# A change to a kernel

A Trainium2 kernel in Tile. Each change is traced through the code before it is run; then its result is given, and at the end why.

## The inputs

From the reference program:

~~~python
D_MODEL = 2048
BATCH = 1
SEQ = 256
DEPTH = 2
CHUNK = 64
EXPAND = 2
D_INNER = EXPAND * D_MODEL
HEAD_DIM = 128
N_HEADS = D_INNER // HEAD_DIM
N_LEFT_CHUNKS = 8
BAND = (N_LEFT_CHUNKS + 1) * CHUNK
REL_CLIP = 256
N_REL = 2 * REL_CLIP + 1
Q_BLOCK = 128
N_A_LAYERS = DEPTH // 2
N_B_LAYERS = DEPTH - N_A_LAYERS
EPS = 1e-6
NEG_INF = -1e30
kernel_name = "yoco_chunked_relbias_forgetting_attn"
_drawn_inputs = setup_inputs
def setup_inputs(seed: int = 0) -> dict:
    key = jax.random.key(seed)
    ks = jax.random.split(key, 16)
    f32 = jnp.float32
    d_scale = D_MODEL ** -0.5
    out_scale = 0.5 * D_INNER ** -0.5
    x = jax.random.normal(ks[0], (BATCH, SEQ, D_MODEL), f32)
    a_norm = 1.0 + 0.02 * jax.random.normal(ks[1], (N_A_LAYERS, D_MODEL), f32)
    a_w_in = d_scale * jax.random.normal(ks[2], (N_A_LAYERS, D_MODEL, 4 * D_INNER), f32)
    a_rel_bias = 0.1 * jax.random.normal(ks[3], (N_A_LAYERS, N_HEADS, N_REL), f32)
    a_w_out = out_scale * jax.random.normal(ks[4], (N_A_LAYERS, D_INNER, D_MODEL), f32)
    kv_norm = 1.0 + 0.02 * jax.random.normal(ks[5], (D_MODEL,), f32)
    kv_w = d_scale * jax.random.normal(ks[6], (D_MODEL, 2 * D_INNER), f32)
    f_w = d_scale * jax.random.normal(ks[7], (D_MODEL, N_HEADS), f32)
    f_b = jnp.linspace(1.0, 5.0, N_HEADS, dtype=f32) + 0.1 * jax.random.normal(ks[8], (N_HEADS,), f32)
    b_norm = 1.0 + 0.02 * jax.random.normal(ks[9], (N_B_LAYERS, D_MODEL), f32)
    b_w_in = d_scale * jax.random.normal(ks[10], (N_B_LAYERS, D_MODEL, 2 * D_INNER), f32)
    b_w_out = out_scale * jax.random.normal(ks[11], (N_B_LAYERS, D_INNER, D_MODEL), f32)
    final_norm = 1.0 + 0.02 * jax.random.normal(ks[12], (D_MODEL,), f32)
    return {"x": x, "a_norm": a_norm, "a_w_in": a_w_in, "a_rel_bias": a_rel_bias,
            "a_w_out": a_w_out, "kv_norm": kv_norm, "kv_w": kv_w, "f_w": f_w,
            "f_b": f_b, "b_norm": b_norm, "b_w_in": b_w_in, "b_w_out": b_w_out,
            "final_norm": final_norm}
def setup_inputs(seed=0):
    import zlib
    import numpy as np
    out = dict(_drawn_inputs(seed))
    spreads = {}
    factors = {'a_norm': 8.0,
     'a_rel_bias': 8.0,
     'kv_norm': 8.0,
     'f_w': 2.932,
     'b_norm': 8.0,
     'final_norm': 2.903}
    for name, (base, spread) in spreads.items():
        noise = np.random.default_rng([zlib.crc32(name.encode()), seed]).standard_normal(out[name].shape)
        drawn = base * np.exp(spread * noise) if base else spread * noise
        out[name] = __import__('jax').numpy.asarray(drawn.astype(out[name].dtype))
    for name, factor in factors.items():
        out[name] = (out[name] * factor).astype(out[name].dtype)
    return out
~~~

## The kernel

This version passes the check below.

~~~python
import numpy as np
from contextlib import ExitStack
import concourse.bass as bass
import concourse.tile as tile
from concourse import mybir
from concourse.masks import make_identity
from concourse._compat import with_exitstack
F32 = mybir.dt.float32
F32R = mybir.dt.float32r
AF = mybir.ActivationFunctionType
OP = mybir.AluOpType
AX = mybir.AxisListType
P = 128
S = 256
NT = S // P
D = 2048
DI = 4096
H = 32
DH = 128
CHUNK = 64
REL = 256
NREL = 2 * REL + 1
EPS = 1e-6
NEG = -1e30
SCALE = DH ** -0.5
KD = D // P
KI = DI // P
HG = 2
NG = H // HG
GC = HG * DH
UN = 512
KB = 2
SQ = 32
RAW = 3
LB = 4
DEPTH = 2
LATE = 8
KEPT = 5
BIG = 8
TERMS = 8
QK_STEPS = {0: 1, 1: 1, 2: 1, 3: 1, 4: 1, 5: 1, 6: 1, 7: 1}
PV_STEPS = {0: 2, 1: 1, 2: 1, 3: 1, 4: 1, 5: 1, 6: 1}
B1_STEPS = {0: 2, 1: 1, 2: 1, 3: 1, 4: 1, 5: 1, 6: 1, 7: 1}
B2_STEPS = {0: 2, 1: 1, 3: 1, 4: 1, 5: 1, 6: 1}
BO_STEPS = {i: 2 if i < 4 else 1 for i in range(16)}
def r32(ap):
    return ap.bitcast(F32)
@with_exitstack
def trunk(ctx, tc, x, a_norm, a_w_in, a_rel, a_w_out, kv_norm, kv_w, f_w, f_b,
          b_norm, b_w_in, b_w_out, final_norm, out):
    nc = tc.nc
    pe, act, dve, pool, sp = nc.tensor, nc.scalar, nc.vector, nc.gpsimd, nc.sync
    const = ctx.enter_context(tc.tile_pool(name="const", bufs=1))
    big = ctx.enter_context(tc.tile_pool(name="big", bufs=16))
    stream = ctx.enter_context(tc.tile_pool(name="stream", bufs=3))
    att = ctx.enter_context(tc.tile_pool(name="att", bufs=1))
    small = ctx.enter_context(tc.tile_pool(name="small", bufs=2))
    ps_acc = ctx.enter_context(tc.tile_pool(name="ps_acc", bufs=4, space=bass.MemoryType.PSUM))
    ps_at = ctx.enter_context(tc.tile_pool(name="ps_at", bufs=4, space=bass.MemoryType.PSUM))
    dram = ctx.enter_context(tc.tile_pool(name="dram", bufs=1, space=bass.MemoryType.DRAM))
    def bank(name):
        return ps_at.tile([P, 512], F32, name=name, tag="at")
    def big_tile(shape, dt, name):
        return big.tile(shape, dt, name=name, tag="big")
    xf = x.rearrange("b (t p) d -> p (b t) d", p=P)
    of = out.rearrange("b (t p) d -> p (b t) d", p=P)
    ident = const.tile([P, P], F32, name="ident")
    make_identity(nc, ident)
    gain = const.tile([P, 3 * KD], F32, name="gain")
    warm = const.tile([P, 1], F32, name="warm")
    pool.memset(warm, 0.0)
    act.activation(warm, warm, AF.Exp)
    def load_gains(norms, k0, eng):
        n = len(norms) * KD
        grow = small.tile([2 * KD, P], F32, name=f"grow{k0}", tag="grow", bufs=1)
        for i, g in enumerate(norms):
            eng.dma_start(out=grow[i * KD:(i + 1) * KD, :], in_=g.rearrange("(k p) -> k p", p=P))
        ps = bank(f"gain_ps{k0}")
        pe.transpose(ps[:, :n], grow[:n], ident[:n, :n])
        return dve.tensor_copy(gain[:, k0:k0 + n], ps[:, :n])
    gain_a = load_gains([a_norm], 0, act)
    GA, GKV, GB = 0, KD, 2 * KD
    def rstd_of(ssq, name):
        v = small.tile([P, NT], F32, name=f"v_{name}", tag="rs_v")
        dve.tensor_scalar(v, ssq, 1.0 / D, EPS, op0=OP.mult, op1=OP.add)
        sd = small.tile([P, NT], F32, name=f"sd_{name}", tag="rs_sd")
        act.activation(sd, v, AF.Sqrt)
        y = small.tile([P, NT], F32, name=f"y_{name}", tag="rs_y")
        dve.reciprocal(y, sd)
        r = const.tile([P, NT], F32, name=f"rstd_{name}")
        e = small.tile([P, NT], F32, name=f"e_{name}", tag="rs_e")
        dve.tensor_mul(e, y, y)
        dve.tensor_mul(e, e, v)
        dve.tensor_scalar(e, e, -0.5, 1.5, op0=OP.mult, op1=OP.add)
        dve.tensor_mul(r, y, e)
        hr = const.tile([P, NT], F32, name=f"half_{name}")
        dve.tensor_scalar(hr, r, 0.5, None, op0=OP.mult)
        return r, hr
    class Stat:
        def __init__(self, name, n):
            self.hi = [big_tile([P, BIG, S], F32R, name=f"{name}h{i}") for i in range(n // BIG)]
            self.lo = [big_tile([P, BIG, S], F32R, name=f"{name}l{i}") for i in range(n // BIG)]
        def h(self, k):
            return self.hi[k // BIG][:, k % BIG, :]
        def l(self, k):
            return self.lo[k // BIG][:, k % BIG, :]
    def advance(side, n=1):
        if side is not None:
            for _ in range(n):
                next(side, None)
    def finish(side):
        advance(side, 99)
    made = []
    def split_x(dst, src_ps, k, g0):
        hi, lo = dst.h(k), dst.l(k)
        gk = gain[:, g0 + k:g0 + k + 1]
        made.append(act.activation(hi, src_ps, AF.Copy, scale=gk))
        dve.scalar_tensor_tensor(lo, src_ps, gk, r32(hi), op0=OP.mult, op1=OP.subtract)
    def x_to_T(src, k0, outs):
        banks = []
        for c in range(0, 4, 2):
            ps = bank(f"xT_{k0 + c}")
            for i in range(2):
                for t in range(NT):
                    pe.transpose(ps[:, i * S + t * P:i * S + (t + 1) * P],
                                 src[t][:, (c + i) * P:(c + i + 1) * P], ident)
            banks.append(ps)
        for c in range(4):
            for dst, g0 in outs:
                split_x(dst, banks[c // 2][:, c % 2 * S:(c % 2 + 1) * S], k0 + c, g0)
            yield
    done = []
    def mm3(acc, lhs, k, t, hi, lo, nk):
        ts = slice(t * P, (t + 1) * P)
        pe.matmul(acc[t], lhs.h(k)[:, ts], hi, start=k == 0, stop=False)
        pe.matmul(acc[t], lhs.h(k)[:, ts], lo, start=False, stop=False)
        done.append(pe.matmul(acc[t], lhs.l(k)[:, ts], hi, start=False, stop=k == nk - 1))
    class Feed:
        def __init__(self, specs):
            self.todo = ((spec, b) for spec in specs for b in range(spec["nk"] // KB))
            self.ready = []
            self.his, self.splits = [], []
        def load(self, spec, b):
            first = spec["name"] == "aqk0" and b < LB // KB
            n = KB if first else LB
            if b % (LB // KB) == 0:
                self.raw = stream.tile([P, LB, UN], F32, name=f"{spec['name']}_raw{b}", tag="raw", bufs=RAW)
            r0 = b * KB % LB
            if first or r0 == 0:
                width = UN // len(spec["segs"])
                wr = spec["w"].rearrange("(k p) c -> p k c", p=P)
                for i, c in enumerate(spec["segs"]):
                    sp.dma_start(out=self.raw[:, r0:r0 + n, i * width:(i + 1) * width],
                                 in_=wr[:, b * KB:b * KB + n, c:c + width])
            return self.raw[:, r0:r0 + KB]
        def begin(self):
            spec, b = next(self.todo, (None, 0))
            return spec and (spec, b, self.load(spec, b))
        def prepare(self, begun=None):
            begun = begun or self.begin()
            if not begun:
                return
            spec, b, raw = begun
            nm, h = spec["name"], b - (spec["nk"] // KB - spec["late"])
            if 0 <= h < spec["kept"]:
                both = big_tile([P, 2, KB, UN], F32R, f"{nm}_keep{b}")
                hi, lo = both[:, 0], both[:, 1]
            else:
                hi = stream.tile([P, KB, UN], F32R, name=f"{nm}_hi{b}", tag="hi")
                lo = stream.tile([P, KB, UN], F32R, name=f"{nm}_lo{b}", tag="lo")
            self.his.append(act.activation(hi, raw, AF.Copy))
            self.splits.append(dve.tensor_sub(lo, raw, r32(hi)))
            self.ready.append((hi, lo))
        def fill(self):
            while len(self.ready) <= DEPTH:
                n = len(self.ready)
                self.prepare()
                if len(self.ready) == n:
                    break
        def get(self):
            self.fill()
            return self.ready.pop(0)
    def spec(name, w, segs, nk, late=0, kept=0):
        return dict(name=name, w=w, segs=segs, nk=nk, late=late, kept=kept)
    specs = []
    for g in range(NG):
        specs.append(spec(f"aqk{g}", a_w_in, [g * GC, DI + g * GC], KD))
        specs.append(spec(f"avg{g}", a_w_in, [2 * DI + g * GC, 3 * DI + g * GC], KD))
    for u in range(4):
        specs.append(spec(f"ao{u}", a_w_out, [u * UN], KI))
    for g in range(NG):
        specs.append(spec(f"bkv{g}", kv_w, [g * GC, DI + g * GC], KD))
        specs.append(spec(f"bqg{g}", b_w_in, [g * GC, DI + g * GC], KD))
    for u in range(4):
        last = u == 3
        specs.append(spec(f"bo{u}", b_w_out, [u * UN], KI, LATE if last else 0, KEPT if last else 0))
    feed = Feed(specs)
    order = iter(specs)
    def unit(lhs):
        sp_ = next(order)
        nk, nb = sp_["nk"], sp_["nk"] // KB
        acc = [ps_acc.tile([P, UN], F32, name=f"{sp_['name']}_acc{t}", tag="acc") for t in range(NT)]
        held = []
        for b in range(nb):
            hi, lo = feed.get()
            hold = b >= nb - sp_["late"]
            if hold:
                held.append((b, hi, lo))
            for j in range(KB):
                for t in range(1 if hold else NT):
                    mm3(acc, lhs, b * KB + j, t, hi[:, j], lo[:, j], nk)
            yield acc
        for b, hi, lo in held:
            for j in range(KB):
                mm3(acc, lhs, b * KB + j, 1, hi[:, j], lo[:, j], nk)
    def flip(dst, src, i):
        for j in range(P // SQ):
            dve.transpose(dst[j * SQ:(j + 1) * SQ, ..., i * SQ:(i + 1) * SQ],
                          src[i * SQ:(i + 1) * SQ, ..., j * SQ:(j + 1) * SQ])
    def evac_scaled(acc, c0, c1, rs, dst):
        for t in range(NT):
            act.activation(dst[:, t], acc[t][:, c0:c1], AF.Copy, scale=rs[:, t:t + 1])
    def split(src, tag):
        hi = att.tile(list(src.shape), F32R, name=f"{tag}h", tag=f"{tag}h")
        act.activation(hi, src, AF.Copy)
        lo = att.tile(list(src.shape), F32R, name=f"{tag}l", tag=f"{tag}l")
        dve.tensor_sub(lo, src, r32(hi))
        return hi, lo
    def dot3(out_, a, b, stop=True):
        pe.matmul(out_, a[0], b[0], start=True, stop=False)
        pe.matmul(out_, a[0], b[1], start=False, stop=False)
        pe.matmul(out_, a[1], b[0], start=False, stop=stop)
    def attention(g, bias1, bias0, qkT, vg, half, ocat):
        kh, kl = split(qkT[:, HG:], "wide")
        qh, ql = split(qkT[:, :HG, P:], "q1")
        yield
        s1p = bank("s1p")[:, :].rearrange("p (i s) -> p i s", i=HG)
        s0p = bank("s0p")[:, :HG * P].rearrange("p (i s) -> p i s", i=HG)
        for i in range(HG):
            dot3(s1p[:, i], (qh[:, i], ql[:, i]), (kh[:, i], kl[:, i]))
        for i in range(HG):
            pe.matmul(s0p[:, i], qkT[:, i, :P], qkT[:, HG + i, :P], start=True, stop=True)
        s = att.tile([P, HG, 1 + NT, P], F32, name="s", tag="s")
        sv = s.rearrange("p i c k -> p i (c k)")
        nm = small.tile([P, NT, HG], F32, name="nm")
        sm = small.tile([P, NT, HG], F32, name="sm")
        for t, sp_, s_, bias in ((1, s1p, sv[:, :, P:], bias1), (0, s0p, sv[:, :, :P], bias0)):
            dve.scalar_tensor_tensor(s_, sp_, SCALE, bias, op0=OP.mult, op1=OP.add)
            dve.tensor_reduce(nm[:, t], s_, axis=AX.X, op=OP.max, negate=True)
            for i in range(HG):
                act.activation(s_[:, i], s_[:, i], AF.Exp, bias=nm[:, t, i:i + 1],
                               accum_out=sm[:, t, i:i + 1])
            yield
        pT = att.tile([P, HG, 1 + NT, P], F32, name="pT")
        for b in range(P // SQ):
            flip(pT, s, b)
            yield
        ph, pl = split(pT[:, :, :NT].rearrange("p i c q -> p i (c q)"), "wide")
        c = small.tile([P, NT, HG], F32, name="csc")
        dve.reciprocal(c, sm)
        dve.tensor_mul(c, c, half[:, :, None].to_broadcast([P, NT, HG]))
        (vh, vl, v1), gs = vg()
        for t in range(NT):
            for i in range(HG):
                cols = slice(i * DH, (i + 1) * DH)
                act.activation(gs[:, t, cols], gs[:, t, cols], AF.Copy, scale=c[:, t, i:i + 1])
        yield
        gT = att.tile([P, HG, NT, P], F32, name="gT", tag="s")
        gsv, gTv = gs.rearrange("p t (i d) -> p t i d", d=DH), gT.rearrange("p i t q -> p t i q")
        for b in range(P // SQ):
            flip(gTv, gsv, b)
            if b % 2:
                yield
        op = bank("op").rearrange("p (i s) -> p i s", i=HG)
        for i in range(HG):
            cols = slice(i * DH, (i + 1) * DH)
            dot3(op[:, i], (vh[:, cols], vl[:, cols]), (ph[:, i], pl[:, i]), False)
            pe.matmul(op[:, i, P:], v1[:, cols], pT[:, i, NT], start=False, stop=True)
        yield
        oT = att.tile([P, HG, S], F32, name="oT", tag="pT")
        dve.tensor_mul(oT, op, gT.rearrange("p i t q -> p i (t q)"))
        h0 = g * HG
        hi = ocat.hi[h0 // BIG][:, h0 % BIG:h0 % BIG + HG, :]
        lo = ocat.lo[h0 // BIG][:, h0 % BIG:h0 % BIG + HG, :]
        act.activation(hi, oT, AF.Copy)
        dve.tensor_sub(lo, oT, r32(hi))
        yield
    def v_split(acc, c0, rs):
        hi = att.tile([P, GC], F32R, name="vh")
        lo = att.tile([P, GC], F32R, name="vl")
        v1 = att.tile([P, GC], F32, name="v1")
        src = acc[0][:, c0:c0 + GC]
        act.activation(hi, src, AF.Copy, scale=rs[:, 0:1])
        dve.scalar_tensor_tensor(lo, src, rs[:, 0:1], r32(hi), op0=OP.mult, op1=OP.subtract)
        act.activation(v1, acc[1][:, c0:c0 + GC], AF.Copy, scale=rs[:, 1:2])
        return hi, lo, v1
    def flip_rows(qkT, rows_, c0, c1):
        dst = qkT[:, c0:c1].rearrange("p c (t q) -> p t c q", t=NT)
        src = rows_.rearrange("p t (c d) -> p t c d", d=DH)[:, :, c0:c1]
        for b in range(P // SQ):
            flip(dst, src, b)
            yield
    def rows(n, name):
        return att.tile([P, NT, n], F32, name=name, tag=name)
    def heads(name):
        return att.tile([P, 2 * HG, S], F32, name=name, tag="qkT")
    def gate_from(acc, c0, half):
        gs = att.tile([P, NT, GC], F32, name="gs")
        for t in range(NT):
            th = gs[:, t]
            act.activation(th, acc[t][:, c0:c0 + GC], AF.Tanh, scale=half[:, t:t + 1])
            dve.scalar_tensor_tensor(gs[:, t], th, 1.0, acc[t][:, c0:c0 + GC], op0=OP.add, op1=OP.mult)
        return gs
    xT = Stat("xT", KD)
    xs = [big_tile([P, D], F32, name=f"x{t}") for t in range(NT)]
    ssq = const.tile([P, NT, 4], F32, name="ssq")
    def load_x(q):
        cs = slice(q * UN, (q + 1) * UN)
        for t in range(NT):
            sp.dma_start(out=xs[t][:, cs], in_=xf[:, t, cs])
    def flip_x(q):
        cs = slice(q * UN, (q + 1) * UN)
        return x_to_T([xs[t][:, cs] for t in range(NT)], q * 4, [(xT, GA)])
    def norm_a():
        junk = att.tile([P, UN], F32, name="junk", tag="s")
        for q in range(4):
            cs = slice(q * UN, (q + 1) * UN)
            for t in range(NT):
                dve.scalar_tensor_tensor(junk, xs[t][:, cs], 1.0, xs[t][:, cs],
                                         op0=OP.mult, op1=OP.mult, accum_out=ssq[:, t, q:q + 1])
        tot = const.tile([P, NT], F32, name="tot")
        dve.tensor_reduce(tot, ssq, axis=AX.X, op=OP.add)
        return rstd_of(tot, "a")
    def first():
        for q in range(1, 4):
            load_x(q)
            with tc.issue_after(done[-1].ins):
                finish(flip_x(q))
            yield
            yield
    with tc.issue_after(gain_a.ins):
        load_x(0)
        raw0 = feed.begin()
        splits = flip_x(0)
        next(splits)
        with tc.issue_after(made[-1].ins):
            feed.prepare(raw0)
        with tc.issue_after(feed.his[0].ins):
            finish(splits)
            with tc.issue_after(made[-1].ins):
                feed.fill()
    ahead = first()
    oA = Stat("oA", KI)
    def side_a(g, accs):
        tb = att.tile([P, HG, S], F32, name="tb", tag="tb")
        for lo_, hi_, c0 in ((0, CHUNK, CHUNK), (CHUNK, P, 0)):
            sp.dma_start(out=tb[lo_:hi_, :, c0:], in_=bass.AP(
                tensor=a_rel.tensor, offset=a_rel.offset + g * HG * NREL + REL + 1 - P + lo_ + c0,
                ap=[[1, hi_ - lo_], [NREL, HG], [1, S - c0]]))
        pool.memset(tb[:CHUNK, :, :CHUNK], NEG)
        bias1 = tb[:, :, ::-1]
        bias0 = tb[:, :, P - 1::-1]
        qk = rows(UN, "qk")
        evac_scaled(accs["qk"], 0, UN, rsA, qk)
        yield
        qkT = heads("qkT")
        yield from flip_rows(qkT, qk, 0, 2 * HG)
        def vg():
            return accs["v"], accs["g"]
        yield from attention(g, bias1, bias0, qkT, vg, halfA, oA)
    def close_vg(accs):
        accs["v"] = v_split(accs["vg"], 0, rsA)
        accs["g"] = gate_from(accs["vg"], GC, halfA)
    def drive(gen, side, steps):
        acc = None
        for i, acc in enumerate(gen):
            advance(side, steps.get(i, 0))
        return acc
    prev = None
    for g in range(NG):
        accs = {}
        accs["qk"] = drive(unit(xT),
                           prev if g else ahead, PV_STEPS if g else {i: 1 for i in range(8)})
        if g == 0:
            load_gains([kv_norm, b_norm], KD, sp)
            with tc.issue_after(feed.splits[4].ins):
                rsA, halfA = norm_a()
        finish(prev)
        prev = side_a(g, accs)
        advance(prev)
        accs["vg"] = drive(unit(xT), prev, QK_STEPS)
        close_vg(accs)
    x1d = dram.tile([P, NT, D], F32, name="x1d")
    ssq1 = const.tile([P, NT, 4], F32, name="ssq1")
    xkv = Stat("xkv", KD)
    xb = Stat("xb", KD)
    def x1_to_T(xin, u):
        xinT = heads("xinT")
        for _ in flip_rows(xinT, xin, 0, 2 * HG):
            yield
        for i in range(4):
            for dst, g0 in ((xkv, GKV), (xb, GB)):
                split_x(dst, xinT[:, i], u * 4 + i, g0)
            yield
    for u in range(4):
        cs = slice(u * UN, (u + 1) * UN)
        xin = rows(UN, "qk")
        for t in range(NT):
            sp.dma_start(out=xin[:, t], in_=xf[:, t, cs])
        acc = drive(unit(oA), prev, BO_STEPS if u else PV_STEPS)
        finish(prev)
        prev = None
        for t in range(NT):
            dve.tensor_add(xin[:, t], acc[t], xin[:, t])
            sp.dma_start(out=x1d[:, t, cs], in_=xin[:, t])
        if u < 3:
            prev = x1_to_T(xin, u)
        else:
            finish(x_to_T([xin[:, t] for t in range(NT)], u * 4, [(xkv, GKV), (xb, GB)]))
        for t in range(NT):
            act.activation(att.tile([P, UN], F32, name="junk", tag="s"), xin[:, t], AF.Square, accum_out=ssq1[:, t, u:u + 1])
    tot1 = const.tile([P, NT], F32, name="tot1")
    dve.tensor_reduce(tot1, ssq1, axis=AX.X, op=OP.add)
    rsB, halfB = rstd_of(tot1, "b")
    fw = att.tile([P, KD, H], F32, name="fw", tag="s")
    sp.dma_start(out=fw, in_=f_w.rearrange("(k p) h -> p k h", p=P))
    fwh = att.tile([P, KD, H], F32R, name="fwh", tag="wideh")
    fwl = att.tile([P, KD, H], F32R, name="fwl", tag="widel")
    act.activation(fwh, fw, AF.Copy)
    dve.tensor_sub(fwl, fw, r32(fwh))
    fb = const.tile([P, H], F32, name="fb")
    sp.dma_start(out=fb, in_=bass.AP(tensor=f_b.tensor, offset=f_b.offset, ap=[[0, P], [1, H]]))
    cum = const.tile([P, NT, H], F32, name="cum")
    cumd = dram.tile([H, S], F32, name="cumd")
    def forget():
        zp = bank("zp")[:H, :S]
        for k in range(KD):
            pe.matmul(zp, fwh[:, k], xkv.h(k), start=k == 0, stop=False)
            pe.matmul(zp, fwl[:, k], xkv.h(k), start=False, stop=False)
            pe.matmul(zp, fwh[:, k], xkv.l(k), start=False, stop=k == KD - 1)
        zT = const.tile([H, S], F32, name="cTs")
        act.activation(zT, zp, AF.Copy)
        yield
        ps = bank("fps")
        for t in range(NT):
            pe.transpose(ps[:, t * H:(t + 1) * H], zT[:, t * P:(t + 1) * P], ident[:H, :H])
        n = NT * H
        wt = att.tile([P, 6, n], F32, name="f_work", tag="s")
        w = {nm: wt[:, i] for i, nm in enumerate(("z", "a", "e", "s", "s2", "q"))}
        w["l"] = const.tile([P, n], F32, name="f_l")
        for t in range(NT):
            dve.scalar_tensor_tensor(w["z"][:, t * H:(t + 1) * H], ps[:, t * H:(t + 1) * H],
                                     rsB[:, t:t + 1], fb, op0=OP.mult, op1=OP.add)
        dve.scalar_tensor_tensor(w["a"], w["z"], -1.0, w["z"], op0=OP.mult, op1=OP.max)
        act.activation(w["e"], w["a"], AF.Exp, scale=-1.0)
        dve.tensor_scalar(w["s2"], w["e"], 2.0, None, op0=OP.add)
        dve.reciprocal(w["s"], w["s2"])
        dve.tensor_mul(w["s"], w["s"], w["e"])
        dve.tensor_mul(w["s2"], w["s"], w["s"])
        dve.tensor_scalar(w["q"], w["s2"], 1.0 / (2 * TERMS + 1), None, op0=OP.mult)
        for i in range(TERMS - 1, 0, -1):
            dve.scalar_tensor_tensor(w["q"], w["q"], 1.0 / (2 * i + 1), w["s2"], op0=OP.add, op1=OP.mult)
        dve.scalar_tensor_tensor(w["q"], w["q"], 1.0, w["s"], op0=OP.add, op1=OP.mult)
        dve.tensor_scalar(w["a"], w["z"], 0.0, None, op0=OP.min)
        dve.scalar_tensor_tensor(w["l"], w["q"], -2.0, w["a"], op0=OP.mult, op1=OP.add)
        yield
        triu = att.tile([P, P], F32, name="triu", tag="vh")
        pool.memset(triu, 1.0)
        pool.affine_select(out=triu, in_=triu, compare_op=OP.is_ge, fill=0.0, base=0,
                           pattern=[[1, P]], channel_multiplier=-1)
        ones = att.tile([P, P], F32, name="ones", tag="vl")
        pool.memset(ones, 1.0)
        cp = bank("cp")
        for t in range(NT):
            for c in range(t + 1):
                pe.matmul(cp[:, t * H:(t + 1) * H], triu if c == t else ones, w["l"][:, c * H:(c + 1) * H],
                          start=c == 0, stop=c == t)
        dve.tensor_copy(cum, cp[:, :n].rearrange("p (t h) -> p t h", t=NT))
        yield
        cT = bank("cT")
        for t in range(NT):
            pe.transpose(cT[:H, t * P:(t + 1) * P], cum[:, t], ident)
        dve.tensor_copy(zT, cT[:H, :S])
        sp.dma_start(out=cumd, in_=zT)
        yield
    oB = Stat("oB", KI)
    def side_b(g, accs):
        cb = att.tile([P, HG, S], F32, name="cb", tag="tb")
        sp.dma_start(out=cb, in_=bass.AP(tensor=cumd.tensor, offset=cumd.offset + g * HG * S,
                                           ap=[[0, P], [S, HG], [1, S]]))
        d0 = att.tile([P, HG, P], F32, name="d0")
        for i in range(HG):
            h = g * HG + i
            act.activation(d0[:, i], cb[:, i, :P], AF.Identity, bias=cum[:, 0, h:h + 1], scale=-1.0)
            act.activation(cb[:, i], cb[:, i], AF.Identity, bias=cum[:, 1, h:h + 1], scale=-1.0)
        for ap in (cb[:, :, P:], d0):
            pool.affine_select(out=ap, in_=ap, compare_op=OP.is_ge, fill=NEG, base=0,
                               pattern=[[0, HG], [-1, P]], channel_multiplier=1)
        qk = rows(UN, "qk")
        evac_scaled(accs["kv"], 0, GC, rsB, qk[:, :, GC:])
        v = v_split(accs["kv"], GC, rsB)
        yield
        qkT = heads("qkT")
        yield from flip_rows(qkT, qk, HG, 2 * HG)
        evac_scaled(accs["qg"], 0, GC, rsB, qk[:, :, :GC])
        gs = gate_from(accs["qg"], GC, halfB)
        yield
        yield from flip_rows(qkT, qk, 0, HG)
        yield from attention(g, cb, d0, qkT, lambda: (v, gs), halfB, oB)
    prev = None
    fg = forget()
    for g in range(NG):
        accs = {}
        accs["kv"] = drive(unit(xkv), prev, B1_STEPS)
        accs["qg"] = drive(unit(xb),
                           prev if g else fg, B2_STEPS if g else {1: 1, 2: 1, 4: 1, 6: 1})
        finish(prev)
        prev = side_b(g, accs)
        advance(prev, 6)
    gfin = big_tile([P, D], F32, name="gfin")
    sp.dma_start(out=gfin, in_=bass.AP(tensor=final_norm.tensor, offset=final_norm.offset, ap=[[0, P], [1, D]]))
    ssq2 = const.tile([P, NT, 4], F32, name="ssq2")
    xg = [big_tile([P, D], F32, name=f"xg{t}") for t in range(NT)]
    def residual(acc, xin, u, t):
        cs = slice(u * UN, (u + 1) * UN)
        dve.tensor_add(xin[:, t], acc[t], xin[:, t])
        act.activation(att.tile([P, UN], F32, name="junk", tag="s"), xin[:, t], AF.Square,
                       accum_out=ssq2[:, t, u:u + 1])
        dve.scalar_tensor_tensor(xg[t][:, cs], xin[:, t], -0.5, gfin[:, cs], op0=OP.mult, op1=OP.mult)
    part = const.tile([P, NT], F32, name="part")
    def norm_head():
        dve.tensor_reduce(part, ssq2[:, :, :3], axis=AX.X, op=OP.add)
        dve.tensor_scalar(part, part, 1.0 / D, EPS, op0=OP.mult, op1=OP.add)
    def finish_tile(t):
        w = small.tile([P, 5], F32, name=f"fin{t}", tag="fin")
        v, sd, y, e, r = (w[:, i:i + 1] for i in range(5))
        dve.tensor_scalar(v, ssq2[:, t, 3:4], 1.0 / D, part[:, t:t + 1], op0=OP.mult, op1=OP.add)
        act.activation(sd, v, AF.Sqrt)
        dve.reciprocal(y, sd)
        dve.scalar_tensor_tensor(e, y, v, y, op0=OP.mult, op1=OP.mult)
        dve.scalar_tensor_tensor(r, e, -3.0, y, op0=OP.add, op1=OP.mult)
        for u in range(4):
            cs = slice(u * UN, (u + 1) * UN)
            if u % 2:
                act.activation(xg[t][:, cs], xg[t][:, cs], AF.Copy, scale=r)
            else:
                dve.tensor_scalar(xg[t][:, cs], xg[t][:, cs], r, None, op0=OP.mult)
            sp.dma_start(out=of[:, t, cs], in_=xg[t][:, cs])
    for u in range(4):
        xin = rows(UN, "qk")
        sp.dma_start(out=xin, in_=x1d[:, :, u * UN:(u + 1) * UN])
        last = u == 3
        acc = drive(unit(oB), prev, BO_STEPS)
        finish(prev)
        prev = None
        for t in range(NT):
            residual(acc, xin, u, t)
            if u == 2 and t == 1:
                norm_head()
            if last:
                finish_tile(t)
_INS = ["x", "a_norm", "a_w_in", "a_rel_bias", "a_w_out", "kv_norm", "kv_w", "f_w", "f_b",
        "b_norm", "b_w_in", "b_w_out", "final_norm"]
_LAYER = {"a_norm", "a_w_in", "a_rel_bias", "a_w_out", "b_norm", "b_w_in", "b_w_out"}
def kernel(**inputs):
    import concourse.bacc as bacc
    from concourse.bass_utils import run_bass_kernel_spmd
    nc = bacc.Bacc("TRN2", target_bir_lowering=False, num_devices=1)
    arrays, args = {}, []
    for name in _INS:
        a = np.ascontiguousarray(inputs[name])
        if name in _LAYER:
            a = a.reshape(a.shape[1:])
        arrays[f"in_{name}"] = a
        args.append(nc.dram_tensor(f"in_{name}", a.shape, mybir.dt.from_np(a.dtype), kind="ExternalInput").ap())
    o = nc.dram_tensor("out_0", (1, S, D), F32, kind="ExternalOutput").ap()
    with tile.TileContext(nc) as tc:
        trunk(tc, *args, o)
    r = run_bass_kernel_spmd(nc, [arrays], core_ids=[0])
    return r.results[0]["out_0"]
~~~

## The check

Each version is built for the chip and then run in the instruction-level simulator with its race detector on. The run must end, and the outputs must be finite and agree with the reference within bounds. A version can fail by a data race, a semaphore race, a deadlock, NaN or inf, wrong values, a read of memory that it has not written, or a refusal by the build. The simulator fills memory that was never written with NaN and refuses most reads of bytes that still belong to an earlier tile. Tile gives a tile its slot at its first write; tiles of one tag take their slots in the order in which the code first writes them, while other ready work may be reordered; a deadlock over slots is found when the kernel is built.

## Change 1, to the kernel above

~~~diff
--- before.py
+++ after.py
@@ -31,22 +31,24 @@
 UN = 512
 KB = 2
 SQ = 32
+NQ = P // SQ
 RAW = 3
-LB = 4
-DEPTH = 2
+SPLIT = 4
+DEPTH = 3
 LATE = 8
 KEPT = 5
 BIG = 8
 TERMS = 8
-QK_STEPS = {0: 1, 1: 1, 2: 1, 3: 1, 4: 1, 5: 1, 6: 1, 7: 1}
-PV_STEPS = {0: 2, 1: 1, 2: 1, 3: 1, 4: 1, 5: 1, 6: 1}
-B1_STEPS = {0: 2, 1: 1, 2: 1, 3: 1, 4: 1, 5: 1, 6: 1, 7: 1}
-B2_STEPS = {0: 2, 1: 1, 3: 1, 4: 1, 5: 1, 6: 1}
-BO_STEPS = {i: 2 if i < 4 else 1 for i in range(16)}
+QK_STEPS = {0: 1, 4: 1, 5: 1, 6: 1}
+PV_STEPS = {0: 1, 4: 1, 5: 1, 6: 1}
+B1_STEPS = {0: 1, 4: 1, 5: 1, 6: 1}
+B2_STEPS = {0: 1, 4: 1, 5: 1, 6: 1}
+XT_STEPS = {0: 1, 4: 1, 5: 1, 6: 1, 7: 1}
+LAST_STEPS = {0: 1, 4: 1, 5: 1, 6: 1, 7: 1, 11: 1, 12: 1, 13: 1}
 def r32(ap):
     return ap.bitcast(F32)
 @with_exitstack
-def trunk(ctx, tc, x, a_norm, a_w_in, a_rel, a_w_out, kv_norm, kv_w, f_w, f_b,
+def trunk(ctx, tc, x, x_t, a_norm, a_w_in, a_rel, a_w_out, kv_norm, kv_w, f_w, f_b,
           b_norm, b_w_in, b_w_out, final_norm, out):
     nc = tc.nc
     pe, act, dve, pool, sp = nc.tensor, nc.scalar, nc.vector, nc.gpsimd, nc.sync
@@ -111,8 +113,8 @@
     def finish(side):
         advance(side, 99)
     made = []
-    def split_x(dst, src_ps, k, g0):
-        hi, lo = dst.h(k), dst.l(k)
+    def split_x(dst, src_ps, k, g0, like=lambda v: v):
+        hi, lo = like(dst.h(k)), like(dst.l(k))
         gk = gain[:, g0 + k:g0 + k + 1]
         made.append(act.activation(hi, src_ps, AF.Copy, scale=gk))
         dve.scalar_tensor_tensor(lo, src_ps, gk, r32(hi), op0=OP.mult, op1=OP.subtract)
@@ -141,18 +143,9 @@
             self.ready = []
             self.his, self.splits = [], []
         def load(self, spec, b):
-            first = spec["name"] == "aqk0" and b < LB // KB
-            n = KB if first else LB
-            if b % (LB // KB) == 0:
-                self.raw = stream.tile([P, LB, UN], F32, name=f"{spec['name']}_raw{b}", tag="raw", bufs=RAW)
-            r0 = b * KB % LB
-            if first or r0 == 0:
-                width = UN // len(spec["segs"])
-                wr = spec["w"].rearrange("(k p) c -> p k c", p=P)
-                for i, c in enumerate(spec["segs"]):
-                    sp.dma_start(out=self.raw[:, r0:r0 + n, i * width:(i + 1) * width],
-                                 in_=wr[:, b * KB:b * KB + n, c:c + width])
-            return self.raw[:, r0:r0 + KB]
+            raw = stream.tile([P, KB, UN], F32, name=f"{spec['name']}_raw{b}", tag="raw", bufs=RAW)
+            sp.dma_start(out=raw, in_=spec["w"][b])
+            return raw
         def begin(self):
             spec, b = next(self.todo, (None, 0))
             return spec and (spec, b, self.load(spec, b))
@@ -166,8 +159,8 @@
                 both = big_tile([P, 2, KB, UN], F32R, f"{nm}_keep{b}")
                 hi, lo = both[:, 0], both[:, 1]
             else:
-                hi = stream.tile([P, KB, UN], F32R, name=f"{nm}_hi{b}", tag="hi")
-                lo = stream.tile([P, KB, UN], F32R, name=f"{nm}_lo{b}", tag="lo")
+                hi = stream.tile([P, KB, UN], F32R, name=f"{nm}_hi{b}", tag="hi", bufs=SPLIT)
+                lo = stream.tile([P, KB, UN], F32R, name=f"{nm}_lo{b}", tag="lo", bufs=SPLIT)
             self.his.append(act.activation(hi, raw, AF.Copy))
             self.splits.append(dve.tensor_sub(lo, raw, r32(hi)))
             self.ready.append((hi, lo))
@@ -180,20 +173,20 @@
         def get(self):
             self.fill()
             return self.ready.pop(0)
-    def spec(name, w, segs, nk, late=0, kept=0):
-        return dict(name=name, w=w, segs=segs, nk=nk, late=late, kept=kept)
+    def spec(name, w, nk, late=0, kept=0):
+        return dict(name=name, w=w, nk=nk, late=late, kept=kept)
     specs = []
     for g in range(NG):
-        specs.append(spec(f"aqk{g}", a_w_in, [g * GC, DI + g * GC], KD))
-        specs.append(spec(f"avg{g}", a_w_in, [2 * DI + g * GC, 3 * DI + g * GC], KD))
+        specs.append(spec(f"aqk{g}", a_w_in[2 * g], KD))
+        specs.append(spec(f"avg{g}", a_w_in[2 * g + 1], KD))
     for u in range(4):
-        specs.append(spec(f"ao{u}", a_w_out, [u * UN], KI))
+        specs.append(spec(f"ao{u}", a_w_out[u], KI))
     for g in range(NG):
-        specs.append(spec(f"bkv{g}", kv_w, [g * GC, DI + g * GC], KD))
-        specs.append(spec(f"bqg{g}", b_w_in, [g * GC, DI + g * GC], KD))
+        specs.append(spec(f"bkv{g}", kv_w[g], KD))
+        specs.append(spec(f"bqg{g}", b_w_in[g], KD))
     for u in range(4):
         last = u == 3
-        specs.append(spec(f"bo{u}", b_w_out, [u * UN], KI, LATE if last else 0, KEPT if last else 0))
+        specs.append(spec(f"bo{u}", b_w_out[u], KI, LATE if last else 0, KEPT if last else 0))
     feed = Feed(specs)
     order = iter(specs)
     def unit(lhs):
@@ -213,35 +206,49 @@
         for b, hi, lo in held:
             for j in range(KB):
                 mm3(acc, lhs, b * KB + j, 1, hi[:, j], lo[:, j], nk)
-    def flip(dst, src, i):
-        for j in range(P // SQ):
-            dve.transpose(dst[j * SQ:(j + 1) * SQ, ..., i * SQ:(i + 1) * SQ],
-                          src[i * SQ:(i + 1) * SQ, ..., j * SQ:(j + 1) * SQ])
+    def turn(src, n, name):
+        y = att.tile([P, NQ, n, SQ], F32, name=f"{name}Y", tag="Y")
+        dve.transpose(y, src.rearrange("p n (j u) -> p j n u", u=SQ))
+        z = att.tile([P, NQ, n, SQ], F32, name=f"{name}Z", tag="Z")
+        for i in range(NQ):
+            for j in range(NQ):
+                sp.dma_start(out=z[j * SQ:(j + 1) * SQ, i], in_=y[i * SQ:(i + 1) * SQ, j])
+        return z
     def evac_scaled(acc, c0, c1, rs, dst):
         for t in range(NT):
             act.activation(dst[:, t], acc[t][:, c0:c1], AF.Copy, scale=rs[:, t:t + 1])
-    def split(src, tag):
-        hi = att.tile(list(src.shape), F32R, name=f"{tag}h", tag=f"{tag}h")
-        act.activation(hi, src, AF.Copy)
-        lo = att.tile(list(src.shape), F32R, name=f"{tag}l", tag=f"{tag}l")
-        dve.tensor_sub(lo, src, r32(hi))
+    def split(srcs, tag):
+        n, nt = len(srcs), srcs[0].shape[1]
+        hi = att.tile([P, n, nt * P], F32R, name=f"{tag}h", tag=f"{tag}h")
+        lo = att.tile([P, n, nt * P], F32R, name=f"{tag}l", tag=f"{tag}l")
+        for k, src in enumerate(srcs):
+            h, l = (v[:, k].rearrange("p (t i u) -> p t i u", t=nt, u=SQ) for v in (hi, lo))
+            act.activation(h, src, AF.Copy)
+            dve.tensor_sub(l, src, r32(h))
         return hi, lo
     def dot3(out_, a, b, stop=True):
         pe.matmul(out_, a[0], b[0], start=True, stop=False)
         pe.matmul(out_, a[0], b[1], start=False, stop=False)
         pe.matmul(out_, a[1], b[0], start=False, stop=stop)
-    def attention(g, bias1, bias0, qkT, vg, half, ocat):
-        kh, kl = split(qkT[:, HG:], "wide")
-        qh, ql = split(qkT[:, :HG, P:], "q1")
+    def attention(g, bias1, bias0, qk, vg, half, ocat):
+        z = turn(qk.rearrange("p t (c d) -> p (t c) d", d=DH), NT * 2 * HG, "qk")
+        qkT = z.rearrange("p i (t c) u -> p c t i u", t=NT)
+        yield
+        kh, kl = split([qkT[:, HG + i] for i in range(HG)], "wide")
+        qh, ql = split([qkT[:, i, 1:] for i in range(HG)], "q1")
+        q0 = att.tile([P, HG, P], F32, name="q0", tag="oT")
+        act.activation(q0.rearrange("p h (i u) -> p h i u", u=SQ),
+                       qkT[:, :HG, 0], AF.Copy)
         yield
         s1p = bank("s1p")[:, :].rearrange("p (i s) -> p i s", i=HG)
         s0p = bank("s0p")[:, :HG * P].rearrange("p (i s) -> p i s", i=HG)
         for i in range(HG):
             dot3(s1p[:, i], (qh[:, i], ql[:, i]), (kh[:, i], kl[:, i]))
         for i in range(HG):
-            pe.matmul(s0p[:, i], qkT[:, i, :P], qkT[:, HG + i, :P], start=True, stop=True)
-        s = att.tile([P, HG, 1 + NT, P], F32, name="s", tag="s")
-        sv = s.rearrange("p i c k -> p i (c k)")
+            pe.matmul(s0p[:, i], q0[:, i], qkT[:, HG + i, 0], start=True, stop=True)
+        NB = 1 + NT
+        sg = att.tile([P, HG * NB + NT * HG, P], F32, name="sg", tag="R")
+        sv = sg[:, :HG * NB].rearrange("p (i c) k -> p i (c k)", i=HG)
         nm = small.tile([P, NT, HG], F32, name="nm")
         sm = small.tile([P, NT, HG], F32, name="sm")
         for t, sp_, s_, bias in ((1, s1p, sv[:, :, P:], bias1), (0, s0p, sv[:, :, :P], bias0)):
@@ -250,35 +257,32 @@
             for i in range(HG):
                 act.activation(s_[:, i], s_[:, i], AF.Exp, bias=nm[:, t, i:i + 1],
                                accum_out=sm[:, t, i:i + 1])
-            yield
-        pT = att.tile([P, HG, 1 + NT, P], F32, name="pT")
-        for b in range(P // SQ):
-            flip(pT, s, b)
-            yield
-        ph, pl = split(pT[:, :, :NT].rearrange("p i c q -> p i (c q)"), "wide")
+            if t:
+                yield
+        yield
         c = small.tile([P, NT, HG], F32, name="csc")
         dve.reciprocal(c, sm)
         dve.tensor_mul(c, c, half[:, :, None].to_broadcast([P, NT, HG]))
         (vh, vl, v1), gs = vg()
         for t in range(NT):
             for i in range(HG):
-                cols = slice(i * DH, (i + 1) * DH)
-                act.activation(gs[:, t, cols], gs[:, t, cols], AF.Copy, scale=c[:, t, i:i + 1])
-        yield
-        gT = att.tile([P, HG, NT, P], F32, name="gT", tag="s")
-        gsv, gTv = gs.rearrange("p t (i d) -> p t i d", d=DH), gT.rearrange("p i t q -> p t i q")
-        for b in range(P // SQ):
-            flip(gTv, gsv, b)
-            if b % 2:
-                yield
+                act.activation(sg[:, HG * NB + t * HG + i], gs[:, t, i * DH:(i + 1) * DH], AF.Copy,
+                               scale=c[:, t, i:i + 1])
+        z = turn(sg, HG * NB + NT * HG, "sg")
+        pT = z[:, :, :HG * NB].rearrange("p i (h c) u -> p h c i u", h=HG)
+        gT = z[:, :, HG * NB:].rearrange("p i (t h) u -> p h t i u", t=NT)
+        yield
+        ph, pl = split([pT[:, i, :NT] for i in range(HG)], "wide")
+        yield
         op = bank("op").rearrange("p (i s) -> p i s", i=HG)
         for i in range(HG):
             cols = slice(i * DH, (i + 1) * DH)
             dot3(op[:, i], (vh[:, cols], vl[:, cols]), (ph[:, i], pl[:, i]), False)
             pe.matmul(op[:, i, P:], v1[:, cols], pT[:, i, NT], start=False, stop=True)
         yield
-        oT = att.tile([P, HG, S], F32, name="oT", tag="pT")
-        dve.tensor_mul(oT, op, gT.rearrange("p i t q -> p i (t q)"))
+        oT = att.tile([P, HG, S], F32, name="oT", tag="oT")
+        for i in range(HG):
+            dve.tensor_mul(*(v[:, i].rearrange("p (t i u) -> p t i u", t=NT, u=SQ) for v in (oT, op)), gT[:, i])
         h0 = g * HG
         hi = ocat.hi[h0 // BIG][:, h0 % BIG:h0 % BIG + HG, :]
         lo = ocat.lo[h0 // BIG][:, h0 % BIG:h0 % BIG + HG, :]
@@ -294,16 +298,8 @@
         dve.scalar_tensor_tensor(lo, src, rs[:, 0:1], r32(hi), op0=OP.mult, op1=OP.subtract)
         act.activation(v1, acc[1][:, c0:c0 + GC], AF.Copy, scale=rs[:, 1:2])
         return hi, lo, v1
-    def flip_rows(qkT, rows_, c0, c1):
-        dst = qkT[:, c0:c1].rearrange("p c (t q) -> p t c q", t=NT)
-        src = rows_.rearrange("p t (c d) -> p t c d", d=DH)[:, :, c0:c1]
-        for b in range(P // SQ):
-            flip(dst, src, b)
-            yield
     def rows(n, name):
-        return att.tile([P, NT, n], F32, name=name, tag=name)
-    def heads(name):
-        return att.tile([P, 2 * HG, S], F32, name=name, tag="qkT")
+        return att.tile([P, NT, n], F32, name=name, tag="R")
     def gate_from(acc, c0, half):
         gs = att.tile([P, NT, GC], F32, name="gs")
         for t in range(NT):
@@ -312,17 +308,16 @@
             dve.scalar_tensor_tensor(gs[:, t], th, 1.0, acc[t][:, c0:c0 + GC], op0=OP.add, op1=OP.mult)
         return gs
     xT = Stat("xT", KD)
+    xr = [big_tile([P, BIG, S], F32, name=f"xr{i}") for i in range(KD // BIG)]
     xs = [big_tile([P, D], F32, name=f"x{t}") for t in range(NT)]
     ssq = const.tile([P, NT, 4], F32, name="ssq")
-    def load_x(q):
-        cs = slice(q * UN, (q + 1) * UN)
-        for t in range(NT):
-            sp.dma_start(out=xs[t][:, cs], in_=xf[:, t, cs])
-    def flip_x(q):
-        cs = slice(q * UN, (q + 1) * UN)
-        return x_to_T([xs[t][:, cs] for t in range(NT)], q * 4, [(xT, GA)])
+    def load_xT(k0, k1):
+        sp.dma_start(out=xr[k0 // BIG][:, k0 % BIG:k0 % BIG + k1 - k0], in_=x_t[:, k0:k1])
+    def split_xT(k0, k1):
+        for k in range(k0, k1):
+            split_x(xT, xr[k // BIG][:, k % BIG], k, GA)
     def norm_a():
-        junk = att.tile([P, UN], F32, name="junk", tag="s")
+        junk = att.tile([P, UN], F32, name="junk", tag="tb")
         for q in range(4):
             cs = slice(q * UN, (q + 1) * UN)
             for t in range(NT):
@@ -332,23 +327,28 @@
         dve.tensor_reduce(tot, ssq, axis=AX.X, op=OP.add)
         return rstd_of(tot, "a")
     def first():
-        for q in range(1, 4):
-            load_x(q)
-            with tc.issue_after(done[-1].ins):
-                finish(flip_x(q))
+        for k in range(4, KD, 2):
+            split_xT(k, k + 2)
             yield
-            yield
+        for t in range(NT):
+            sp.dma_start(out=xs[t], in_=xf[:, t])
+        yield
     with tc.issue_after(gain_a.ins):
-        load_x(0)
+        load_xT(0, 2)
         raw0 = feed.begin()
-        splits = flip_x(0)
-        next(splits)
+        load_xT(2, 4)
+        split_xT(0, 1)
         with tc.issue_after(made[-1].ins):
             feed.prepare(raw0)
-        with tc.issue_after(feed.his[0].ins):
-            finish(splits)
-            with tc.issue_after(made[-1].ins):
-                feed.fill()
+        split_xT(1, 2)
+        raw1 = feed.begin()
+        load_xT(4, 8)
+        split_xT(2, 4)
+        feed.prepare(raw1)
+        feed.prepare()
+        load_xT(8, 12)
+        feed.prepare()
+        load_xT(12, 16)
     ahead = first()
     oA = Stat("oA", KI)
     def side_a(g, accs):
@@ -363,27 +363,27 @@
         qk = rows(UN, "qk")
         evac_scaled(accs["qk"], 0, UN, rsA, qk)
         yield
-        qkT = heads("qkT")
-        yield from flip_rows(qkT, qk, 0, 2 * HG)
         def vg():
             return accs["v"], accs["g"]
-        yield from attention(g, bias1, bias0, qkT, vg, halfA, oA)
+        yield from attention(g, bias1, bias0, qk, vg, halfA, oA)
     def close_vg(accs):
         accs["v"] = v_split(accs["vg"], 0, rsA)
         accs["g"] = gate_from(accs["vg"], GC, halfA)
-    def drive(gen, side, steps):
+    def drive(gen, side, steps, at=None, do=None):
         acc = None
         for i, acc in enumerate(gen):
             advance(side, steps.get(i, 0))
+            if i == at:
+                do()
         return acc
     prev = None
     for g in range(NG):
         accs = {}
         accs["qk"] = drive(unit(xT),
-                           prev if g else ahead, PV_STEPS if g else {i: 1 for i in range(8)})
+                           prev if g else ahead, PV_STEPS if g else {i: 1 for i in range(7)})
         if g == 0:
             load_gains([kv_norm, b_norm], KD, sp)
-            with tc.issue_after(feed.splits[4].ins):
+            with tc.issue_after(feed.splits[6].ins):
                 rsA, halfA = norm_a()
         finish(prev)
         prev = side_a(g, accs)
@@ -395,20 +395,27 @@
     xkv = Stat("xkv", KD)
     xb = Stat("xb", KD)
     def x1_to_T(xin, u):
-        xinT = heads("xinT")
-        for _ in flip_rows(xinT, xin, 0, 2 * HG):
-            yield
+        z = turn(xin.rearrange("p t (c d) -> p (t c) d", d=P), NT * 4, "xin")
+        xinT = z.rearrange("p i (t c) u -> p c t i u", t=NT)
+        yield
         for i in range(4):
             for dst, g0 in ((xkv, GKV), (xb, GB)):
-                split_x(dst, xinT[:, i], u * 4 + i, g0)
+                for t in range(NT):
+                    split_x(dst, xinT[:, i, t], u * 4 + i, g0,
+                            lambda v: v[:, t * P:(t + 1) * P].rearrange("p (i u) -> p i u", u=SQ))
             yield
+    def xin_loader(src, cs):
+        held = []
+        def load():
+            held.append(att.tile([P, NT, UN], F32, name="xin", tag="R"))
+            sp.dma_start(out=held[0], in_=src[:, :, cs])
+        return load, held
     for u in range(4):
         cs = slice(u * UN, (u + 1) * UN)
-        xin = rows(UN, "qk")
-        for t in range(NT):
-            sp.dma_start(out=xin[:, t], in_=xf[:, t, cs])
-        acc = drive(unit(oA), prev, BO_STEPS if u else PV_STEPS)
+        load, xin = xin_loader(xf, cs)
+        acc = drive(unit(oA), prev, XT_STEPS if u else PV_STEPS, 8, load)
         finish(prev)
+        xin = xin[0]
         prev = None
         for t in range(NT):
             dve.tensor_add(xin[:, t], acc[t], xin[:, t])
@@ -418,11 +425,11 @@
         else:
             finish(x_to_T([xin[:, t] for t in range(NT)], u * 4, [(xkv, GKV), (xb, GB)]))
         for t in range(NT):
-            act.activation(att.tile([P, UN], F32, name="junk", tag="s"), xin[:, t], AF.Square, accum_out=ssq1[:, t, u:u + 1])
+            act.activation(att.tile([P, UN], F32, name="junk", tag="tb"), xin[:, t], AF.Square, accum_out=ssq1[:, t, u:u + 1])
     tot1 = const.tile([P, NT], F32, name="tot1")
     dve.tensor_reduce(tot1, ssq1, axis=AX.X, op=OP.add)
     rsB, halfB = rstd_of(tot1, "b")
-    fw = att.tile([P, KD, H], F32, name="fw", tag="s")
+    fw = att.tile([P, KD, H], F32, name="fw", tag="tb")
     sp.dma_start(out=fw, in_=f_w.rearrange("(k p) h -> p k h", p=P))
     fwh = att.tile([P, KD, H], F32R, name="fwh", tag="wideh")
     fwl = att.tile([P, KD, H], F32R, name="fwl", tag="widel")
@@ -445,7 +452,7 @@
         for t in range(NT):
             pe.transpose(ps[:, t * H:(t + 1) * H], zT[:, t * P:(t + 1) * P], ident[:H, :H])
         n = NT * H
-        wt = att.tile([P, 6, n], F32, name="f_work", tag="s")
+        wt = att.tile([P, 6, n], F32, name="f_work", tag="tb")
         w = {nm: wt[:, i] for i, nm in enumerate(("z", "a", "e", "s", "s2", "q"))}
         w["l"] = const.tile([P, n], F32, name="f_l")
         for t in range(NT):
@@ -499,14 +506,10 @@
         qk = rows(UN, "qk")
         evac_scaled(accs["kv"], 0, GC, rsB, qk[:, :, GC:])
         v = v_split(accs["kv"], GC, rsB)
-        yield
-        qkT = heads("qkT")
-        yield from flip_rows(qkT, qk, HG, 2 * HG)
         evac_scaled(accs["qg"], 0, GC, rsB, qk[:, :, :GC])
         gs = gate_from(accs["qg"], GC, halfB)
         yield
-        yield from flip_rows(qkT, qk, 0, HG)
-        yield from attention(g, cb, d0, qkT, lambda: (v, gs), halfB, oB)
+        yield from attention(g, cb, d0, qk, lambda: (v, gs), halfB, oB)
     prev = None
     fg = forget()
     for g in range(NG):
@@ -516,7 +519,7 @@
                            prev if g else fg, B2_STEPS if g else {1: 1, 2: 1, 4: 1, 6: 1})
         finish(prev)
         prev = side_b(g, accs)
-        advance(prev, 6)
+        advance(prev, 1)
     gfin = big_tile([P, D], F32, name="gfin")
     sp.dma_start(out=gfin, in_=bass.AP(tensor=final_norm.tensor, offset=final_norm.offset, ap=[[0, P], [1, D]]))
     ssq2 = const.tile([P, NT, 4], F32, name="ssq2")
@@ -524,7 +527,7 @@
     def residual(acc, xin, u, t):
         cs = slice(u * UN, (u + 1) * UN)
         dve.tensor_add(xin[:, t], acc[t], xin[:, t])
-        act.activation(att.tile([P, UN], F32, name="junk", tag="s"), xin[:, t], AF.Square,
+        act.activation(att.tile([P, UN], F32, name="junk", tag="tb"), xin[:, t], AF.Square,
                        accum_out=ssq2[:, t, u:u + 1])
         dve.scalar_tensor_tensor(xg[t][:, cs], xin[:, t], -0.5, gfin[:, cs], op0=OP.mult, op1=OP.mult)
     part = const.tile([P, NT], F32, name="part")
@@ -547,11 +550,11 @@
                 dve.tensor_scalar(xg[t][:, cs], xg[t][:, cs], r, None, op0=OP.mult)
             sp.dma_start(out=of[:, t, cs], in_=xg[t][:, cs])
     for u in range(4):
-        xin = rows(UN, "qk")
-        sp.dma_start(out=xin, in_=x1d[:, :, u * UN:(u + 1) * UN])
+        load, xin = xin_loader(x1d, slice(u * UN, (u + 1) * UN))
         last = u == 3
-        acc = drive(unit(oB), prev, BO_STEPS)
+        acc = drive(unit(oB), prev, LAST_STEPS, 9, load)
         finish(prev)
+        xin = xin[0]
         prev = None
         for t in range(NT):
             residual(acc, xin, u, t)
@@ -559,18 +562,33 @@
                 norm_head()
             if last:
                 finish_tile(t)
-_INS = ["x", "a_norm", "a_w_in", "a_rel_bias", "a_w_out", "kv_norm", "kv_w", "f_w", "f_b",
+_INS = ["x", "x_t", "a_norm", "a_w_in", "a_rel_bias", "a_w_out", "kv_norm", "kv_w", "f_w", "f_b",
         "b_norm", "b_w_in", "b_w_out", "final_norm"]
-_LAYER = {"a_norm", "a_w_in", "a_rel_bias", "a_w_out", "b_norm", "b_w_in", "b_w_out"}
+def _units(w, starts):
+    k = w.shape[0] // P
+    out = []
+    for parts in starts:
+        n = UN // len(parts)
+        cols = np.concatenate([w[:, c:c + n] for c in parts], axis=1)
+        out.append(cols.reshape(k // KB, KB, P, UN).transpose(0, 2, 1, 3))
+    return np.ascontiguousarray(np.stack(out))
 def kernel(**inputs):
     import concourse.bacc as bacc
     from concourse.bass_utils import run_bass_kernel_spmd
+    given = {n: np.asarray(a) for n, a in inputs.items()}
+    for name in ("a_norm", "a_w_in", "a_rel_bias", "a_w_out", "b_norm", "b_w_in", "b_w_out"):
+        given[name] = given[name].reshape(given[name].shape[1:])
+    given["x_t"] = given["x"].reshape(S, KD, P).transpose(2, 1, 0)
+    pairs = [[i * DI + g * GC, (i + 1) * DI + g * GC] for g in range(NG) for i in (0, 2)]
+    given["a_w_in"] = _units(given["a_w_in"], pairs)
+    for name in ("kv_w", "b_w_in"):
+        given[name] = _units(given[name], pairs[::2])
+    for name in ("a_w_out", "b_w_out"):
+        given[name] = _units(given[name], [[u * UN] for u in range(4)])
     nc = bacc.Bacc("TRN2", target_bir_lowering=False, num_devices=1)
     arrays, args = {}, []
     for name in _INS:
-        a = np.ascontiguousarray(inputs[name])
-        if name in _LAYER:
-            a = a.reshape(a.shape[1:])
+        a = np.ascontiguousarray(given[name])
         arrays[f"in_{name}"] = a
         args.append(nc.dram_tensor(f"in_{name}", a.shape, mybir.dt.from_np(a.dtype), kind="ExternalInput").ap())
     o = nc.dram_tensor("out_0", (1, S, D), F32, kind="ExternalOutput").ap()
~~~

### Trace

1. Hunks in order.
- Constants: `LB` and `BO_STEPS` go, `SPLIT = 4` and `DEPTH = 3` come, the step tables shrink.
- `split_x` gains `like`.
- `Feed.load`: one DMA per block from repacked weights; raw tiles shrink to [P, 2, 512]; hi/lo take 4 slots.
- `flip` becomes `turn`, with tags `Y`, `Z` and 16 SBUF-to-SBUF DMAs.
- `split` takes a list; attention uses `q0` (tag `oT`) and `sg` (tag `R`).
- x arrives transposed in `xr` (tag `big`).
- `junk`, `fw`, `f_work` move to tag `tb`; `qk`, `sg`, `xin` share `R`.
- `drive` gains `at`/`do`; the `xin` load is delayed.
- `kernel` repacks weights on the host.

2. Host layout. `pairs` lists, for each g, i=0 and then i=2, so entry 2g is [g·256, 4096+g·256] and 2g+1 is [8192+g·256, 12288+g·256]. These match the old segs for aqk and avg. `pairs[::2]` keeps i=0, as kv_w and b_w_in need. `cols.reshape(k // KB, KB, P, UN).transpose(0, 2, 1, 3)` gives [nb, P, KB, UN], with row (b·2+j)·128+p at [b, p, j]; the old `(k p)` view named the same element. `x_t` is [P, 16, 256], x[s, k·128+p]. Values and shapes agree.

3. Feed slots. Start-up prepares b0..b3 in `todo` order (raw0, raw1, then two `prepare()`), so ready = 4. Raw has 3 slots; b3's raw needs raw0, already read by its two split instructions. First `get`: 4 > DEPTH, pop, 3 left. Second `get` prepares b4 into the fifth hi, whose slot is b0's; b0's matmuls are already written. Middle trips repeat this. In the last unit, b=8..15 are held: 8..12 sit in `big`, 13..15 take three of four stream slots. b13 is prepared at `get` of b=10, when the other stream blocks (up to 7) have all their matmuls written. No circular wait there.

4. Start of xT. Blocks 0 and 1 read k=0..3, split before the unit. `first()` step 0 splits k=4,5, needed by block 2; step 5 splits 14,15, needed by block 7. Step 6 loads `xs`, which `norm_a` reads afterwards. `{i: 1 for i in range(7)}` supplies exactly 7 advances. `feed.splits[6]` exists: 4+7 = 11 splits by then. `issue_after` edges all point to earlier instructions.

5. `big`, 16 slots of 8192 bytes: xT 4, xr 2, xs 2, oA 8 = 16. xkv and xb need 8 and reuse xT, xr, xs, all past their last reader by unit ao1. oB's 8 take oA's. Then gfin 1, xg 2, keeps 5 = 8 replace xkv and xb. It closes exactly.

6. Space. Stream before: 24576+24576 = 49152; now 12288+32768 = 45056. att before: 28672. att now: R, Y, Z 3·5120 = 15360, tb 2048, wide 4096, q1 2048, oT 2048, v 3072, gs 2048, d0 1024 = 31744. Net change −1024 bytes, so the total falls.

7. `turn`. Does one whole-tile transpose plus 16 copies give a true transpose? The Trainium skill's Vector engine page says the DVE transposes independent 32×32 blocks. Then y[32i+r, j, n, c] = src[32i+c, n, 32j+r]. The DMA `z[j * SQ:(j + 1) * SQ, i]` from `y[i * SQ:(i + 1) * SQ, j]` gives z[32j+r, i, n, c] = src[32i+c, n, 32j+r]: z[d, i, n, u] = src[32i+u, n, d]. All 16 (i, j) pairs cover z entirely. In `p j n u` there are three free dims, as many as the old `flip` had. Each DMA steps partitions only in dim 0, with contiguous runs.

8. Views of z. qk has n = t·4+c; `"p i (t c) u -> p c t i u"` gives [P,4,2,4,32], and (i u) rebuilds the query in order. `split` of `qkT[:, HG + i]` writes [P,2,256]; `qkT[:, i, 1:]` keeps the t dim, so nt=1 and qh is [P,2,128]. sg has 6 score rows, i·3+c, and 4 gate rows, 6+t·2+i; pT and gT unpack in those orders. Score rows: `sv[:, :, P:]` fills c=1,2 and `sv[:, :, :P]` fills c=0. All ten rows are written before the second `turn`.

9. Operand legality. `tensor_sub(l, src, r32(h))` and the final `tensor_mul` have three free dims, within the three 3-D patterns the skill gives for the two-tensor layout on the scalar-operand page. All start at partition 0, so no split-quadrant inputs; `op` is the only PSUM input. The moving operands `qkT[:, HG + i, 0]` and `pT[:, i, NT]` are [P,4,32] against a [P,128] output: 128 elements on both sides. Whether the builder wants equal ranks the Trainium skill does not say; the stationary `q0` was made contiguous, while moving operands stay strided. This stays a small open risk.

10. Step counts, layer A. `advance(prev)` does the evacuation. QK_STEPS gives four: turn; splits; t=1 softmax; t=0 softmax. It stops before `vg()`, and `close_vg` then fills `accs["v"]`. PV_STEPS gives four: scale and turn; ph split; op; oT. Had a fifth step run early, `accs["v"]` would be a KeyError; four is the exact count.

11. Single-slot `R`. qk is last read by the first turn, then sg is written, then read by the second turn at PV step 0, before the next side_a's qk. For ao0, `load` at i=8 follows step 0, so sg is done. oA heads 30,31 are written at step 6, ahead of block 15. For u=1..3 the side is x1_to_T: turn at 0, four split steps at 4..7, load at 8; earlier `xin` readers (turn, Square, x1d store) all precede it.

12. `Z`, `Y`, `oT`, `wide`. The first z is last read by the s0p matmul, written before the second turn. q0 is read by s0p before oT; kh by s1p before ph. Each release is behind accesses already written, so no slot cycle appears.

13. Layer B. `advance(prev, 1)` now performs cb, v, both evacuations and gate, so both acc pairs free before the next unit. Eight yields remain: B1 has four steps, B2 four. The last group uses LAST_STEPS: turn 0, split 4, softmax 5 and 6, sg turn 7, load at 9, then 11, 12, 13. Heads 30,31 of oB are ready after 13, before block 15. `f_work` follows fw's split on `tb`, and cb follows after `finish(fg)`; triu and ones leave vh/vl before v_split.

14. `split_x` with `like`: the lambda is called at once, so t is current; hi view [P,4,32] matches `xinT[:, i, t]`. No removed name (`heads`, `flip`, `LB`, `segs`, `_LAYER`) is still used.

15. Weighing. No race, unwritten read or slot cycle was found, and the arithmetic is that of the old order. The riskiest access is the delayed `xin` write into `R` beside sg; `LAST_STEPS` placing the sg turn at 7, before the load at 9, closes it. The residual doubt is the rank of the moving matmul operands. The forecast is a pass.

Verdict before the run: it passes the check (chance of passing: 80 in 100).

### Result

The version passed the check.

## Why change 1 passed

A near version deadlocked:

~~~text
DeadlockException: Deadlock detected!
Tile sg_15071 (needed by I-15074, InstTensorScalarPtr from kernel.py::254) is waiting for a slot of tag 'R' of pool 'att' (bufs=1); all of that tag's slots are held by xin_14916.
Tile junk_15309 (needed by I-15310, InstActivation from kernel.py::524) is waiting for a slot of tag 'tb' of pool 'att' (bufs=1); all of that tag's slots are held by cb_14881.
Tile bo3_acc0_15920 (needed by I-15928, InstMatmult from kernel.py::136) is waiting for a slot of tag 'acc' of pool 'ps_acc' (bufs=4); all of that tag's slots are held by bo1_acc0_15318, bo1_acc1_15319, bo2_acc0_15618, bo2_acc1_15619.
[cut]
~~~

From that version to this one:

~~~diff
--- before.py
+++ after.py
@@ -44,5 +44,6 @@
 B1_STEPS = {0: 1, 4: 1, 5: 1, 6: 1}
 B2_STEPS = {0: 1, 4: 1, 5: 1, 6: 1}
-BO_STEPS = {0: 1, 4: 1, 5: 1, 6: 1, 7: 1}
+XT_STEPS = {0: 1, 4: 1, 5: 1, 6: 1, 7: 1}
+LAST_STEPS = {0: 1, 4: 1, 5: 1, 6: 1, 7: 1, 11: 1, 12: 1, 13: 1}
 def r32(ap):
     return ap.bitcast(F32)
@@ -369,8 +370,10 @@
         accs["v"] = v_split(accs["vg"], 0, rsA)
         accs["g"] = gate_from(accs["vg"], GC, halfA)
-    def drive(gen, side, steps):
+    def drive(gen, side, steps, at=None, do=None):
         acc = None
         for i, acc in enumerate(gen):
             advance(side, steps.get(i, 0))
+            if i == at:
+                do()
         return acc
     prev = None
@@ -402,13 +405,16 @@
                             lambda v: v[:, t * P:(t + 1) * P].rearrange("p (i u) -> p i u", u=SQ))
             yield
-    def xin_tile():
-        return att.tile([P, NT, UN], F32, name="xin", tag="R")
+    def xin_loader(src, cs):
+        held = []
+        def load():
+            held.append(att.tile([P, NT, UN], F32, name="xin", tag="R"))
+            sp.dma_start(out=held[0], in_=src[:, :, cs])
+        return load, held
     for u in range(4):
         cs = slice(u * UN, (u + 1) * UN)
-        xin = xin_tile()
-        for t in range(NT):
-            sp.dma_start(out=xin[:, t], in_=xf[:, t, cs])
-        acc = drive(unit(oA), prev, BO_STEPS if u else PV_STEPS)
+        load, xin = xin_loader(xf, cs)
+        acc = drive(unit(oA), prev, XT_STEPS if u else PV_STEPS, 8, load)
         finish(prev)
+        xin = xin[0]
         prev = None
         for t in range(NT):
@@ -545,9 +551,9 @@
             sp.dma_start(out=of[:, t, cs], in_=xg[t][:, cs])
     for u in range(4):
-        xin = xin_tile()
-        sp.dma_start(out=xin, in_=x1d[:, :, u * UN:(u + 1) * UN])
+        load, xin = xin_loader(x1d, slice(u * UN, (u + 1) * UN))
         last = u == 3
-        acc = drive(unit(oB), prev, BO_STEPS)
+        acc = drive(unit(oB), prev, LAST_STEPS, 9, load)
         finish(prev)
+        xin = xin[0]
         prev = None
         for t in range(NT):
~~~

The easiest place to break was tag `R`, one slot shared by `qk`, `sg` and `xin`, at the first unit of the last loop. There the last `side_b` still runs beside the unit. In the near version `xin` was loaded before `drive`, so its first write preceded that of `sg`, which `BO_STEPS` reaches at block 5.

The message closes the ring. `sg_15071` waits for `R`, held by `xin_14916`. That tile is still needed by the `residual` code, where `junk_15309` waits for `tb`, held by `cb_14881`. `cb` is the bias read by the softmax instruction that first writes `sg`. The listed holders of `acc` are bo1 and bo2, so the wait of `bo3_acc0_15920` is a consequence.

In this version `drive(unit(oB), prev, LAST_STEPS, 9, load)` writes `xin` after block 9. The softmax has read `cb` at block 5 (its part at block 6 reads `d0`), and the second `turn` has read `sg` at block 7. The rule is the stated one: a slot is taken at first write, in code order.

Blocks 11, 12 and 13 also finish heads 30 and 31 before block 15 reads them. The near version left those three steps to `finish(prev)`, after the unit's code; that bo0 no longer holds `acc` likely shows its matmuls did not wait for them. The resulting early read was not run.

On a chip. No chip run of this version is shown, and a pass in the simulator leaves that open.

The trace in hindsight. Steps 11 and 13 decided it, and step 15 named the right line; the trace did not spell out the `junk`/`cb` half of the ring on `tb`. Step 13 is false in "cb follows after `finish(fg)`": the code calls `finish(prev)`, with `prev` None at g = 0. The forget work is complete because `{1: 1, 2: 1, 4: 1, 6: 1}` gives four advances for its four yields. The other counts hold: 16 `big` slots, 31744 bytes of `att` against 28672, and 45056 of `stream` against 49152. Step 9's doubt about a [P,4,32] moving operand against a [P,128] output is settled for the build and the simulator only. No step rested on left-out lines.

To carry over. When tiles come to share a one-slot tag, compare the code order of their first writes with the steps of any generator still running, and follow what the holder's last reader itself waits for. Check too that the generator's remaining steps write their outputs before the unit's code reads them.
